# A change to a kernel

A Trainium2 kernel in Tile for eight cores. Each change is traced through the code before it is run; then its result is given, and at the end why.

## The inputs

From the reference program:

~~~python
D_MODEL = 1024
BATCH = 1
SEQ = 1024
DEPTH = 2
N_MIXERS = 2
N_LRU = (DEPTH + 1) // 2
N_FOX = DEPTH // 2
D_RNN = D_MODEL
LRU_BLOCKS = 16
LRU_BLOCK_DIM = D_RNN // LRU_BLOCKS
CONV_WIDTH = 4
LRU_C = 8.0
N_HEADS = 16
HEAD_DIM = D_MODEL // N_HEADS
Q_BLOCK = 128
D_FF = 4 * D_MODEL
EPS = 1e-6
NEG_INF = -1e30
kernel_name = "hawk_fox_interleaved_trunk"
_drawn_inputs = setup_float32
def setup_float32(seed: int = 0) -> dict:
    key = jax.random.key(0)
    ks = jax.random.split(key, 20)
    f32 = jnp.float32
    nrm = lambda k, shape, fan_in: jax.random.normal(k, shape, f32) * (fan_in ** -0.5)
    a0 = jax.random.uniform(ks[12], (N_LRU, D_RNN), f32, minval=0.9, maxval=0.999)
    return {
        "x": jax.random.normal(ks[0], (BATCH, SEQ, D_MODEL), f32),
        "mix_norm": 1.0 + 0.02 * jax.random.normal(ks[1], (DEPTH, D_MODEL), f32),
        "mlp_norm": 1.0 + 0.02 * jax.random.normal(ks[2], (DEPTH, D_MODEL), f32),
        "mlp_w1": nrm(ks[3], (DEPTH, D_MODEL, D_FF), D_MODEL),
        "mlp_w2": nrm(ks[4], (DEPTH, D_FF, D_MODEL), D_FF),
        "lru_w_in": nrm(ks[5], (N_LRU, D_MODEL, 2 * D_RNN), D_MODEL),
        "lru_conv_w": nrm(ks[6], (N_LRU, CONV_WIDTH, D_RNN), CONV_WIDTH),
        "lru_conv_b": 0.02 * jax.random.normal(ks[7], (N_LRU, D_RNN), f32),
        "lru_w_r": nrm(ks[8], (N_LRU, LRU_BLOCKS, LRU_BLOCK_DIM, LRU_BLOCK_DIM), LRU_BLOCK_DIM),
        "lru_b_r": 0.1 * jax.random.normal(ks[9], (N_LRU, LRU_BLOCKS, LRU_BLOCK_DIM), f32),
        "lru_w_i": nrm(ks[10], (N_LRU, LRU_BLOCKS, LRU_BLOCK_DIM, LRU_BLOCK_DIM), LRU_BLOCK_DIM),
        "lru_b_i": 0.1 * jax.random.normal(ks[11], (N_LRU, LRU_BLOCKS, LRU_BLOCK_DIM), f32),
        "lru_lambda": jnp.log(a0) - jnp.log1p(-a0),
        "lru_w_out": nrm(ks[13], (N_LRU, D_RNN, D_MODEL), D_RNN),
        "fox_w_in": nrm(ks[14], (N_FOX, D_MODEL, 3 * D_MODEL + N_HEADS), D_MODEL),
        "fox_b_f": jax.random.uniform(ks[15], (N_FOX, N_HEADS), f32, minval=1.0, maxval=6.0),
        "fox_q_gain": 1.0 + 0.02 * jax.random.normal(ks[16], (N_FOX, HEAD_DIM), f32),
        "fox_k_gain": 1.0 + 0.02 * jax.random.normal(ks[17], (N_FOX, HEAD_DIM), f32),
        "fox_w_out": nrm(ks[18], (N_FOX, D_MODEL, D_MODEL), D_MODEL),
    }
def setup_float32(seed=0):
    import zlib
    import numpy as np
    out = dict(_drawn_inputs(seed))
    spreads = {}
    factors = {'mix_norm': 4.195,
     'lru_b_r': 5.683,
     'lru_b_i': 3.745,
     'fox_q_gain': 8.0,
     'fox_k_gain': 8.0,
     'mlp_norm': 3.873}
    for name, (base, spread) in spreads.items():
        noise = np.random.default_rng([zlib.crc32(name.encode()), seed]).standard_normal(out[name].shape)
        drawn = base * np.exp(spread * noise) if base else spread * noise
        out[name] = __import__('jax').numpy.asarray(drawn.astype(out[name].dtype))
    for name, factor in factors.items():
        out[name] = (out[name] * factor).astype(out[name].dtype)
    return out
def setup_inputs():
    return {k: jnp.asarray(v).astype(jnp.bfloat16) for k, v in setup_float32(0).items()}
~~~

## The kernel

This version passes the check below. Lines that stand in the diff are not repeated here, as marked.

~~~python
import numpy as np
import ml_dtypes
import concourse.bass as bass
import concourse.tile as tile
from concourse import mybir
BF = mybir.dt.bfloat16
F32 = mybir.dt.float32
AF = mybir.ActivationFunctionType
OP = mybir.AluOpType
AX = mybir.AxisListType
P = 128
S = 1024
CHUNKS = ((0, 256), (256, 768), (768, 1024))
ALL8 = ("core_a", "core_b", "hbm")
GROUPS = [list(range(8))]
def input_shard_spec():
    return {
        "x": (None, None, ALL8),
        "mix_norm": (None, ALL8),
        "mlp_norm": (None, ALL8),
        "mlp_w1": (None, None, ALL8),
        "mlp_w2": (None, ALL8, None),
        "lru_conv_w": (None, None, ALL8),
        "lru_conv_b": (None, ALL8),
        "lru_w_r": (None, ALL8, None, None),
        "lru_b_r": (None, ALL8, None),
        "lru_w_i": (None, ALL8, None, None),
        "lru_b_i": (None, ALL8, None),
        "lru_lambda": (None, ALL8),
        "lru_w_out": (None, None, ALL8),
        "fox_b_f": (None, ALL8),
        "fox_w_out": (None, None, ALL8),
    }
def _consts():
    i = np.arange(P)
    ident = np.eye(P)
    blk = (i[:, None] // 64 == i[None, :] // 64).astype(np.float64)
    msk = np.where(i[None, :] > i[:, None], -1e30, 0.0)
    c = np.concatenate([ident, blk, msk], 1).astype(ml_dtypes.bfloat16)
    u = (i[:, None] <= i[None, :]).astype(np.float32)
    return c, u
def kernel(tc: tile.TileContext, ins: dict, outs: list) -> None:
    nc = tc.nc
    PE, V, A, G = nc.tensor, nc.vector, nc.scalar, nc.gpsimd
    out = outs[0][0]
    cdat, udat = _consts()
    cdram = nc.inline_tensor(cdat, name="cconst")
    udram = nc.inline_tensor(udat, name="uconst")
    x = ins["x"][0]
    with (
# ... lines 51 to 61 stand in the diff
            nc.sync.dma_start(out=xr[:, a:e, :], in_=xsrc[:, a:e, :])
        cc_t = wp.tile([P, 3 * P], BF, name="cc_t")
        nc.scalar.dma_start(out=cc_t[:], in_=cdram[:, :])
        ident, blkones, msk = cc_t[:, 0:P], cc_t[:, P:2 * P], cc_t[:, 2 * P:3 * P]
        vr0 = wp.tile([4, P], BF, name="vr0")
        G.dma_start(out=vr0[0:2, :], in_=ins["mix_norm"][:, :])
        G.dma_start(out=vr0[2:4, :], in_=ins["mlp_norm"][:, :])
        pid_s = nc.sync.partition_id()
        w_in = wp.tile([P, 8, 2, P], BF, name="w_in")
        wi = ins["lru_w_in"][0].rearrange("(k p) c -> p k c", p=P)
        nc.sync.dma_start(out=w_in[:, :, 1, :], in_=wi[:, :, bass.ds(pid_s * P + 1024, P)])
        nc.sync.dma_start(out=w_in[:, :, 0, :], in_=wi[:, :, bass.ds(pid_s * P, P)])
        vrow = wp.tile([32, P], BF, name="vrow")
        V.memset(vrow[:], 0.0)
        nc.sync.dma_start(out=vrow[0:4, :], in_=ins["lru_conv_w"][0])
        nc.sync.dma_start(out=vrow[4:5, :], in_=ins["lru_conv_b"][:, :])
        nc.sync.dma_start(out=vrow[5:6, :], in_=ins["lru_b_r"].rearrange("a b c -> a (b c)"))
        nc.sync.dma_start(out=vrow[6:7, :], in_=ins["lru_b_i"].rearrange("a b c -> a (b c)"))
        nc.sync.dma_start(out=vrow[7:8, :], in_=ins["lru_lambda"][:, :])
        for t in range(2):
            nc.sync.dma_start(out=vrow[8:9, t * 64:t * 64 + 64], in_=ins["fox_q_gain"][:, :])
            nc.sync.dma_start(out=vrow[9:10, t * 64:t * 64 + 64], in_=ins["fox_k_gain"][:, :])
        wri = wp.tile([P, 2, P], BF, name="wri")
        V.memset(wri[:], 0.0)
        for j, nm in enumerate(["lru_w_r", "lru_w_i"]):
            for t in range(2):
                G.dma_start(out=wri[t * 64:t * 64 + 64, j, t * 64:t * 64 + 64], in_=ins[nm][0, t])
        ut = wp.tile([P, P], F32, name="ut")
        bfb = wp.tile([P, 2], BF, name="bfb")
        lw_out = wp.tile([P, 8, P], BF, name="lw_out")
        w1 = [wp.tile([P, 8, 512], BF, name=f"w1_{l}") for l in range(2)]
        w2 = [wp.tile([P, 4, 1024], BF, name=f"w2_{l}") for l in range(2)]
        fq = wp.tile([P, 8, 2, P], BF, name="fq")
        fv = wp.tile([P, 8, 130], BF, name="fv")
        fw_out = wp.tile([P, 8, P], BF, name="fw_out")
        ut = wp.tile([P, P], F32, name="ut")
        bfb = wp.tile([P, 2], BF, name="bfb")
# ... lines 99 to 115 stand in the diff
            ld(ut[:], udram[:, :])
            ld(bfb[:], ins["fox_b_f"][0:1, :].to_broadcast((P, 2)))
# ... lines 118 to 132 stand in the diff
        V.memset(onec[:], 1.0)
        onesb = wp.tile([P, P], BF, name="onesb")
        V.memset(onesb[:], 1.0)
        onesf = wp.tile([P, P], F32, name="onesf")
        V.memset(onesf[:], 1.0)
        meanb = wp.tile([8, P], BF, name="meanb")
        V.memset(meanb[:], 2.0 ** -10)
        col = wp.tile([P, 16], F32, name="col")
        dcol = wp.tile([P, 8], F32, name="dcol")
        gcol = wp.tile([P, 4], F32, name="gcol")
        diag = wp.tile([P, 4, P], BF, name="diag")
        def cl(i):
            return col[:, i:i + 1]
        g_mix, g_mlp = [gcol[:, i:i + 1] for i in (0, 1)], [gcol[:, i:i + 1] for i in (2, 3)]
        convb = cl(4)
        br2, bi2, gq, gk = (dcol[:, i:i + 1] for i in range(4))
        Lh, nLh, L1 = (dcol[:, i:i + 1] for i in (5, 6, 7))
        def softplus_neg(dst, src, shape):
            n1 = ap.tile(shape, F32, tag="sp1", name="sp1")
            n2 = ap.tile(shape, F32, tag="sp2", name="sp2")
            V.tensor_scalar(out=n1[:], in0=src, scalar1=-1.0, scalar2=None, op0=OP.mult)
            V.tensor_tensor(out=n1[:], in0=n1[:], in1=src, op=OP.min)
            A.activation(out=n1[:], in_=n1[:], func=AF.Exp)
            A.activation(out=n1[:], in_=n1[:], func=AF.Ln, bias=onec[:])
            V.tensor_scalar(out=n2[:], in0=src, scalar1=0.0, scalar2=None, op0=OP.min)
            V.tensor_tensor(out=dst, in0=n1[:], in1=n2[:], op=OP.subtract)
        def params0():
            cps = mm_ps([P, 4], BF)
            PE.transpose(out=cps[:], in_=vr0[:], identity=ident[0:4, 0:4])
            V.tensor_copy(out=gcol[:], in_=cps[:])
        def params1():
            cps = mm_ps([P, 32], BF)
            PE.transpose(out=cps[:], in_=vrow[:], identity=ident[0:32, 0:32])
            V.tensor_copy(out=col[:], in_=cps[:, 0:16])
            for k in range(4):
                V.tensor_scalar(out=diag[:, k, :], in0=ident, scalar1=cl(k), scalar2=None, op0=OP.mult)
            V.tensor_scalar(out=dcol[:, 0:2], in0=col[:, 5:7], scalar1=0.5, scalar2=None, op0=OP.mult)
            V.tensor_scalar(out=dcol[:, 2:3], in0=cl(8), scalar1=125.0, scalar2=None, op0=OP.mult)
            V.tensor_scalar(out=dcol[:, 3:4], in0=cl(9), scalar1=1000.0, scalar2=None, op0=OP.mult)
            softplus_neg(dcol[:, 4:5], cl(7), [P, 1])
            V.tensor_scalar(out=dcol[:, 5:6], in0=dcol[:, 4:5], scalar1=-4.0, scalar2=None, op0=OP.mult)
            V.tensor_scalar(out=dcol[:, 6:7], in0=dcol[:, 4:5], scalar1=4.0, scalar2=None, op0=OP.mult)
            V.tensor_scalar(out=dcol[:, 7:8], in0=dcol[:, 4:5], scalar1=-8.0, scalar2=None, op0=OP.mult)
        bufY = bp.tile([P, 8, S], BF, name="bufY")
        bufX = bp.tile([P, 8, S], BF, name="bufX")
        bufG = bp.tile([P, 8, 8, P], BF, name="bufG")
        ssb = [bp.tile([8, S], BF, name=f"ssb{i}") for i in range(4)]
        res = bp.tile([P, S], F32, name="res")
        xb = bp.tile([P, 3 + S], BF, name="xb")
        hs = bp.tile([P, S], F32, name="hs")
        qA = bp.tile([P, S], BF, name="qA")
        qB = bp.tile([P, S], BF, name="qB")
        kA = bp.tile([P, S], BF, name="kA")
        kB = bp.tile([P, S], BF, name="kB")
# ... lines 187 to 207 stand in the diff
        ) as cc:
            sem_i = [0]
            def send(dst, src, acquire, **pat):
                sem = cc.sems[sem_i[0]]
                sem_i[0] += 1
                inc = cc.remote_dma_broadcast_einops(dst, src, remote_sem=sem, **pat)
                cc.wait_inc(sem, inc, acquire=[acquire])
            def allgather(buf, src, c):
                send(buf[:, :, csl(c)], src, buf[:, :, csl(c)], repeat="R p f -> S p R f")
            def send_xg(c, g):
                W = width(c)
# ... lines 219 to 228 stand in the diff
                PE.matmul(ps[:, 0:W], lhsT=onesb[:, 0:1], rhs=sq[:, 0:W], start=True, stop=True)
# ... lines 230 to 235 stand in the diff
                PE.matmul(pb[:, 0:W], lhsT=onesb[0:8, :], rhs=ssb[i][:, csl(c)], start=True, stop=True)
                r = ft()
                A.activation(out=r[:, 0:W], in_=pb[:, 0:W], func=AF.Ln, scale=1.0 / 1024, bias=epsc[:])
# ... lines 239 to 268 stand in the diff
                    PE.matmul(pb[:], lhsT=onesb[0:8, :], rhs=ssb[0][:, sl], start=True, stop=True)
                    A.activation(out=rb0[:, sl], in_=pb[:], func=AF.Ln, scale=1.0 / 1024, bias=epsc[:])
                    A.activation(out=rb0[:, sl], in_=rb0[:, sl], func=AF.Exp, scale=-0.5)
# ... lines 272 to 346 stand in the diff
                                      start=m == 0, stop=m == 3)
                    if (s0 // n) % 2:
# ... lines 349 to 355 stand in the diff
                ps = mm_ps()
                for R in range(8):
                    PE.matmul(ps[:, 0:W], lhsT=ident, rhs=bufY[:, R, csl(c)], start=R == 0, stop=R == 7)
                V.tensor_tensor(out=ps[:, 0:W], in0=ps[:, 0:W], in1=r2, op=OP.mult)
# ... lines 360 to 367 stand in the diff
                nb, b0 = W // P, a0 // P
                pcol = mm_ps([P, 4])
                for j in range(nb):
# ... lines 371 to 378 stand in the diff
                    b = b0 + j
                    ps = mm_ps([P, 130])
                    for k in range(8):
                        PE.matmul(ps[:], lhsT=bufX[:, k, b * P:(b + 1) * P], rhs=fv[:, k, :], start=k == 0, stop=k == 7)
                    V.scalar_tensor_tensor(out=fl[:, :, j], in0=ps[:, P:P + 2], scalar=rc[:, j:j + 1],
                                           in1=bfb[:], op0=OP.mult, op1=OP.add)
                    V.tensor_scalar(out=vt[:, b, :].rearrange("p (t c) -> p t c", t=2)[:, :, 0:64],
                                    in0=ps[:, 0:P].rearrange("p (t c) -> p t c", t=2),
# ... lines 387 to 398 stand in the diff
                    rr = ft()[:, 0:W]
                    A.activation(out=rr, in_=p2[:, 0:W], func=AF.Ln, bias=epsc[:])
                    A.activation(out=rr, in_=rr, func=AF.Exp, scale=-0.5)
                    for t, lo in ((tA, 0), (tB, 64)):
# ... lines 403 to 408 stand in the diff
                pcum = mm_ps([P, 2, nb])
                PE.matmul(pcum[:], lhsT=ut[:], rhs=lf[:], start=True, stop=False)
                PE.matmul(pcum[:], lhsT=onesf[:], rhs=lfp[:, :, b0:b0 + nb], start=False, stop=True)
                csp = ap.tile([P, 2, nb, 4], BF, tag="csp", name="csp")
                cr = ap.tile([P, 2, nb], F32, tag="cr", name="cr")
                V.memset(csp[:, :, :, 0], 1.0)
                V.tensor_copy(out=csp[:, :, :, 1], in_=pcum[:])
                V.tensor_tensor(out=cr[:], in0=pcum[:], in1=csp[:, :, :, 1], op=OP.subtract)
# ... lines 417 to 422 stand in the diff
                        PE.transpose(out=pa[lo:lo + 4, j * P:(j + 1) * P], in_=csp[:, t, j, :], identity=ident)
                V.tensor_copy(out=kA[64:68, csl(c)], in_=pa[64:68, 0:W])
# ... lines 425 to 430 stand in the diff
                nb, b0 = W // P, a0 // P
                npc = (e0 + 511) // 512
# ... lines 433 to 440 stand in the diff
                        for pc, c0 in enumerate(range(0, n, 512)):
                            c1 = min(c0 + 512, n)
                            s = mm_ps()
                            d1 = min(c1, n - P)
                            if d1 > c0:
                                PE.matmul(s[:, 0:d1 - c0], lhsT=ql, rhs=k[0:K, c0:d1], start=True, stop=True)
                            if c1 == n:
                                sd = s[:, d1 - c0:n - c0]
                                PE.matmul(sd, lhsT=ql, rhs=k[0:K, n - P:n], start=True, stop=False)
# ... lines 450 to 469 stand in the diff
                    dg = kb >= b0
                    d0 = off + P if dg else off
                    for hp in range(0, 2, pair):
                        st = mm_ps([P, pair, W])
                        pT = ap.tile([P, pair, W], BF, tag="pT", bufs=4, name="pT")
                        for i, (q, k, K, lo, t) in enumerate(heads[hp:hp + pair]):
                            kk = k[0:K, kb * P:(kb + 1) * P]
                            if dg:
                                PE.matmul(st[:, i, off:off + P], lhsT=kk, rhs=q[0:K, q0:q0 + P], start=True, stop=False)
                                PE.matmul(st[:, i, off:off + P], lhsT=msk, rhs=ident, start=False, stop=True)
# ... lines 480 to 517 stand in the diff
                lambda c: mix1_in(c),
                lambda c: fox_qkv(c),
                lambda c: attn(c),
                lambda c: proj(c, fw_out, g_mlp[1], 3),
# ... lines 522 to 530 stand in the diff
~~~

## The check

Each version is built for the chip and then run in the instruction-level simulator with its race detector on. The run must end, and the outputs must be finite and agree with the reference within bounds. A version can fail by a data race, a semaphore race, a deadlock, NaN or inf, wrong values, a read of memory that it has not written, or a refusal by the build. The simulator fills memory that was never written with NaN and refuses most reads of bytes that still belong to an earlier tile. Tile gives a tile its slot at its first write; tiles of one tag take their slots in the order in which the code first writes them, while other ready work may be reordered; a deadlock over slots is found when the kernel is built.

## Change 1, to the kernel above

~~~diff
--- before.py
+++ after.py
@@ -51,11 +51,11 @@
         tc.sbuf_pool(name="w", bufs=1) as wp,
         tc.sbuf_pool(name="big", bufs=1) as bp,
         tc.sbuf_pool(name="act", bufs=2) as ap,
-        tc.psum_pool(name="ps", bufs=6) as pp,
+        tc.psum_pool(name="ps", bufs=4) as pp,
         tc.psum_pool(name="ps2", bufs=1) as pp2,
     ):
-        def mm_ps(shape=None, dt=F32):
-            return pp.tile(shape or [P, 512], dt, tag="mm", name="mm")
+        def mm_ps(shape=None, dt=F32, tag="mm"):
+            return pp.tile(shape or [P, 512], dt, tag=tag, name="mm", bufs=2 if tag == "mlp" else 4)
         xr = bp.tile([P, 8, P], BF, name="xr")
         xsrc = x.rearrange("(b p) c -> p b c", p=P)
         for (a, e) in ((0, 2), (2, 8)):
@@ -99,17 +99,24 @@
         fw = ins["fox_w_in"][0].rearrange("(k p) c -> p k c", p=P)
         def ld(dst, src):
             nc.sync.dma_start(out=dst, in_=src)
+        def gate(ap_):
+            G.memset(ap_, 0.0)
         def load_lw():
+            gate(lw_out[0:1, 0, 0:1])
             ld(lw_out[:], ins["lru_w_out"][0].rearrange("(k p) c -> p k c", p=P))
         def load_w1(l):
             src = ins["mlp_w1"][l].rearrange("(k p) c -> p k c", p=P)
+            gate(w1[l][0:1, :, 0:1])
             for k in range(0, 8, 2):
                 ld(w1[l][:, k:k + 2, :], src[:, k:k + 2, :])
         def load_w2(l):
             src = ins["mlp_w2"][l].rearrange("(k p) c -> p k c", p=P)
+            gate(w2[l][0:1, :, 0:1])
             for k in range(4):
                 ld(w2[l][:, k, :], src[:, k, :])
         def load_fox():
+            gate(fv[0:1, 0, 0:1])
+            gate(fq[0:1, 0, :, 0:1])
             ld(fv[:, :, 0:P], fw[:, :, bass.ds(pid_s * P + 2048, P)])
             with nc.allow_non_contiguous_dma(reason="two forget columns"):
                 ld(fv[:, :, P:P + 2], fw[:, :, bass.ds(pid_s * 2 + 3072, 2)])
@@ -118,15 +125,17 @@
             for j in range(2):
                 ld(fq[:, :, j, :], fw[:, :, bass.ds(pid_s * P + 1024 * j, P)])
         def load_fw():
+            gate(fw_out[0:1, 0, 0:1])
             ld(fw_out[:], ins["fox_w_out"][0].rearrange("(k p) c -> p k c", p=P))
-        gates = {("lru", 0): [load_lw, lambda: load_w1(0)], ("lru", 1): [lambda: load_w2(0)],
-                 ("mlp0", 0): [load_fox], ("mlp0", 1): [load_fw, lambda: load_w1(1)],
-                 ("qkv", 0): [lambda: load_w2(1)]}
-        def gate_loads(key, inst):
+        gates = {("prep", 0): [load_lw, lambda: load_w1(0)], ("lru", 0): [lambda: load_w2(0)],
+                 ("proj1", 0): [load_fox], ("mlp0", 0): [load_fw, lambda: load_w1(1)],
+                 ("mix", 0): [lambda: load_w2(1)]}
+        def gate_loads(key):
             for f in gates.pop(key, []):
-                with tc.issue_after(inst.ins):
-                    f()
+                f()
         A.preload_act_table_set("natural_log_exp_and_others")
+        zt = wp.tile([P, 512], BF, name="zt")
+        V.memset(zt[:], 0.0)
         epsc = wp.tile([P, 1], F32, name="epsc")
         V.memset(epsc[:], 1e-6)
         onec = wp.tile([P, 1], F32, name="onec")
@@ -187,21 +196,25 @@
         vt = bp.tile([P, 8, 384], BF, name="vt")
         lfp = bp.tile([P, 2, 9], F32, name="lfp")
         def zero_init():
+            V.memset(lfp[:, :, 0:1], 0.0)
             V.memset(xb[:, 0:3], 0.0)
-            G.memset(vt[:], 1.0)
             for t in (qB, kB):
-                G.memset(t[0:64, :], 0.0)
+                V.memset(t[0:64, :], 0.0)
                 V.memset(t[0:4, :], 1.0)
             for t in (qA, kA):
+                V.memset(t[64:128, :], 0.0)
                 V.memset(t[64:68, :], 1.0)
-            V.memset(lfp[:, :, 0:1], 0.0)
+        def zero_init2():
+            G.memset(vt[:], 1.0)
+        def mmt(n, W):
+            return n * W * 0.263 / 512
         def csl(c):
             return slice(*CHUNKS[c])
         def width(c):
             return CHUNKS[c][1] - CHUNKS[c][0]
         def ft():
-            return ap.tile([P, 512], F32, tag="f", bufs=8, name="f")
-        with tc.collective(
+            return ap.tile([P, 512], F32, tag="f", bufs=9, name="f")
+        with tc.manual_schedule(), tc.collective(
             replica_groups=GROUPS,
             shared_outs=[b[:] for b in (bufY, bufX, bufG, *ssb)],
             sems=16 * len(CHUNKS),
@@ -219,10 +232,11 @@
                 xg = ap.tile([P, 512], BF, tag="xg", name="xg")
                 V.tensor_scalar(out=xg[:, 0:W], in0=res[:, csl(c)], scalar1=g, scalar2=None, op0=OP.mult)
                 allgather(bufX, xg[:, 0:W], c)
-            def send_x(i, c, g):
+            def send_x(i, c, g, pe):
                 W = width(c)
                 xn = res[:, csl(c)]
                 send_xg(c, g)
+                yield pe, 0.7 + 1.4 * W / 512
                 sq = ap.tile([P, 512], BF, tag="sq", name="sq")
                 A.activation(out=sq[:, 0:W], in_=xn, func=AF.Square)
                 ps = mm_ps([1, 512])
@@ -230,6 +244,7 @@
                 row = ap.tile([1, 512], BF, tag="row", name="row")
                 V.tensor_copy(out=row[:, 0:W], in_=ps[:, 0:W])
                 send(ssb[i][:, csl(c)], row[:, 0:W], ssb[i][:, csl(c)], repeat="R p f -> S (R p) f")
+                yield mmt(1, W), 1.6 + 2.0 * W / 512
             def rstd_bc(i, c, power):
                 W = width(c)
                 pb = mm_ps()
@@ -239,30 +254,46 @@
                 A.activation(out=r[:, 0:W], in_=r[:, 0:W], func=AF.Exp, scale=power)
                 return r[:, 0:W]
             rb0 = wp.tile([P, S], F32, name="rb0")
+            def warm(n):
+                pw = mm_ps(tag="mlp")
+                for _ in range(n):
+                    PE.matmul(pw[:], lhsT=zt[:, 0:P], rhs=zt[:], start=True, stop=True)
             def prep():
-                ssp = []
+                warm(5)
+                pt = mm_ps([P, S], BF)
+                for j in range(2):
+                    PE.transpose(out=pt[:, j * P:(j + 1) * P], in_=xr[:, j, :], identity=ident)
+                params0()
+                xg = [ap.tile([P, 512], BF, tag="xg0", bufs=3, name="xg0") for _ in CHUNKS]
+                def px(c):
+                    W = width(c)
+                    V.tensor_scalar(out=xg[c][:, 0:W], in0=pt[:, csl(c)], scalar1=g_mix[0], scalar2=None, op0=OP.mult)
+                    allgather(bufX, xg[c][:, 0:W], c)
+                px(0)
+                for j in range(2, 8):
+                    PE.transpose(out=pt[:, j * P:(j + 1) * P], in_=xr[:, j, :], identity=ident)
+                warm(2)
+                px(1)
+                sq = ap.tile([P, S], BF, tag="hid512", bufs=1, name="sq0")
+                pz = []
                 for i in range(2):
-                    ps = mm_ps([P, 512], BF)
-                    for j in range(4):
-                        PE.transpose(out=ps[:, j * P:(j + 1) * P], in_=xr[:, i * 4 + j, :], identity=ident)
                     sl = slice(i * 512, (i + 1) * 512)
-                    V.tensor_copy(out=res[:, sl], in_=ps[:])
-                    sq = ap.tile([P, 512], BF, tag="sq", name="sq")
-                    A.activation(out=sq[:], in_=res[:, sl], func=AF.Square)
-                    pz = mm_ps([1, 512])
-                    PE.matmul(pz[:], lhsT=onesb[:, 0:1], rhs=sq[:], start=True, stop=True)
-                    ssp.append(pz)
-                    if i == 0:
-                        params0()
-                        send_xg(0, g_mix[0])
+                    A.activation(out=sq[:, sl], in_=pt[:, sl], func=AF.Square)
+                    z = mm_ps([1, 512])
+                    PE.matmul(z[:], lhsT=onesb[:, 0:1], rhs=sq[:, sl], start=True, stop=True)
+                    pz.append(z)
+                    warm(2)
                 row = ap.tile([1, S], BF, tag="row0", bufs=1, name="row0")
-                for i in range(2):
-                    V.tensor_copy(out=row[:, i * 512:(i + 1) * 512], in_=ssp[i][:])
+                V.tensor_copy(out=row[:, 0:512], in_=pz[0][:])
+                A.copy(out=row[:, 512:1024], in_=pz[1][:])
                 send(ssb[0][:], row[:], ssb[0][:], repeat="R p f -> S (R p) f")
-                for c in range(1, len(CHUNKS)):
-                    send_xg(c, g_mix[0])
+                px(2)
+                V.tensor_copy(out=res[:, 0:512], in_=pt[:, 0:512])
+                A.copy(out=res[:, 512:1024], in_=pt[:, 512:1024])
+                gate_loads(("prep", 0))
                 params1()
-                zero_init()
+                warm(2)
+            def rb_all():
                 for i in range(2):
                     sl = slice(i * 512, (i + 1) * 512)
                     pb = mm_ps()
@@ -272,75 +303,83 @@
             def lru(c):
                 a0, e0 = CHUNKS[c]
                 W = e0 - a0
+                w = W / 512
                 px = mm_ps()
                 for k in range(8):
                     PE.matmul(px[:, 0:W], lhsT=w_in[:, k, 1, :], rhs=bufX[:, k, csl(c)], start=k == 0, stop=k == 7)
+                if c == 0:
+                    rb_all()
                 rb = rb0[:, csl(c)]
-                i = V.tensor_tensor(out=xb[:, 3 + a0:3 + e0], in0=px[:, 0:W], in1=rb, op=OP.mult)
-                gate_loads(("lru", c), i)
+                V.tensor_tensor(out=xb[:, 3 + a0:3 + e0], in0=px[:, 0:W], in1=rb, op=OP.mult)
+                yield mmt(8, W), 0.2 + 0.6 * (c == 0)
                 pg = mm_ps()
                 for k in range(8):
                     PE.matmul(pg[:, 0:W], lhsT=w_in[:, k, 0, :], rhs=bufX[:, k, csl(c)], start=k == 0, stop=k == 7)
                 pc = mm_ps()
                 for k in range(4):
                     PE.matmul(pc[:, 0:W], lhsT=diag[:, k, :], rhs=xb[:, a0 + k:a0 + k + W], start=k == 0, stop=k == 3)
-                xct = ap.tile([P, 512], BF, tag="xc", name="xc")
+                xct = ap.tile([P, 512], BF, tag="xc", bufs=3, name="xc")
                 xc = xct[:, 0:W]
                 V.tensor_scalar(out=xc, in0=pc[:, 0:W], scalar1=convb, scalar2=None, op0=OP.add)
-                gate = ap.tile([P, 512], BF, tag="gate", name="gate")
+                gate = ap.tile([P, 512], BF, tag="gate", bufs=3, name="gate")
                 gate = gate[:, 0:W]
-                gs = ft()[:, 0:W]
+                gs = ap.tile([P, 512], F32, tag="gs", name="gs")[:, 0:W]
                 V.tensor_tensor(out=gs, in0=pg[:, 0:W], in1=rb, op=OP.mult)
                 pr = mm_ps()
                 PE.matmul(pr[:, 0:W], lhsT=wri[:, 0, :], rhs=xc, start=True, stop=True)
                 pi = mm_ps()
                 PE.matmul(pi[:, 0:W], lhsT=wri[:, 1, :], rhs=xc, start=True, stop=True)
-                tr, ti, tt, a2, a, u = (ft()[:, 0:W] for _ in range(6))
+                yield mmt(14, W), 0.3
+                tr, ti, tt, a2 = (ft()[:, 0:W] for _ in range(4))
+                a, u = tr, ti
                 A.activation(out=gate, in_=gs, func=AF.Gelu_apprx_tanh)
                 A.activation(out=tr, in_=pr[:, 0:W], func=AF.Tanh, scale=0.5, bias=br2)
                 A.activation(out=ti, in_=pi[:, 0:W], func=AF.Tanh, scale=0.5, bias=bi2)
-                last = A.activation(out=tt, in_=tr, func=AF.Tanh, scale=nLh, bias=nLh)
-                with tc.issue_after(last.ins):
-                    pre = A.preload_act_table_set("natural_log_exp_and_others")
-                with tc.issue_after(pre.ins):
-                    A.activation(out=a2, in_=tr, func=AF.Exp, scale=L1, bias=L1)
-                    A.activation(out=a, in_=tr, func=AF.Exp, scale=Lh, bias=Lh)
-                    V.scalar_tensor_tensor(out=u, in0=ti, scalar=1.0, in1=xc, op0=OP.add, op1=OP.mult)
-                    V.scalar_tensor_tensor(out=a2, in0=a2, scalar=1.0, in1=tt, op0=OP.add, op1=OP.mult)
-                    V.tensor_scalar(out=a2, in0=a2, scalar1=1e-19, scalar2=None, op0=OP.max)
-                    A.activation(out=a2, in_=a2, func=AF.Ln)
-                    A.activation(out=a2, in_=a2, func=AF.Exp, scale=0.5)
+                A.activation(out=tt, in_=tr, func=AF.Tanh, scale=nLh, bias=nLh)
+                V.scalar_tensor_tensor(out=u, in0=ti, scalar=1.0, in1=xc, op0=OP.add, op1=OP.mult)
+                yield 0, 1.6 + 2 * w
+                A.preload_act_table_set("natural_log_exp_and_others")
+                A.activation(out=a2, in_=tr, func=AF.Exp, scale=L1, bias=L1)
+                V.scalar_tensor_tensor(out=a2, in0=a2, scalar=1.0, in1=tt, op0=OP.add, op1=OP.mult)
+                V.tensor_scalar(out=a2, in0=a2, scalar1=1e-19, scalar2=None, op0=OP.max)
+                A.activation(out=a, in_=tr, func=AF.Exp, scale=Lh, bias=Lh)
+                A.activation(out=a2, in_=a2, func=AF.Ln)
+                A.activation(out=a2, in_=a2, func=AF.Exp, scale=0.5)
+                yield 0, 1.6 + 2.5 * w
                 V.scalar_tensor_tensor(out=u, in0=u, scalar=0.5, in1=a2, op0=OP.mult, op1=OP.mult)
                 V.tensor_tensor_scan(out=hs[:, csl(c)], data0=a, data1=u,
                                      initial=0.0 if c == 0 else hs[:, a0 - 1:a0], op0=OP.mult, op1=OP.add)
-                y = ap.tile([P, 512], BF, tag="y", name="y")
+                y = ap.tile([P, 512], BF, tag="y", bufs=2, name="y")
                 V.tensor_tensor(out=y[:, 0:W], in0=gate, in1=hs[:, csl(c)], op=OP.mult)
                 allgather(bufY, y[:, 0:W], c)
+                gate_loads(("lru", c))
+                yield 0, 2.6 + 5.0 * w
             def proj(c, w, g, ssi):
                 W = width(c)
                 ps = mm_ps()
                 for k in range(8):
                     PE.matmul(ps[:, 0:W], lhsT=w[:, k, :], rhs=bufY[:, k, csl(c)], start=k == 0, stop=k == 7)
                 V.tensor_tensor(out=res[:, csl(c)], in0=ps[:, 0:W], in1=res[:, csl(c)], op=OP.add)
-                send_x(ssi, c, g)
+                yield from send_x(ssi, c, g, mmt(8, W))
+                gate_loads((f"proj{ssi}", c))
             def mlp(l, c):
                 W = width(c)
                 n = 512 // W
-                hid = ap.tile([P, 4, 512], BF, tag="hid", name="hid")
+                hid = ap.tile([P, 4, W], BF, tag=f"hid{W}", bufs=1, name="hid")
                 for m0 in range(0, 4, n):
-                    ps = mm_ps([P, n, W])
+                    ps = mm_ps([P, n, W], tag="mlp")
                     for m in range(n):
                         for k in range(8):
                             PE.matmul(ps[:, m, :], lhsT=w1[l][:, k, (m0 + m) * P:(m0 + m + 1) * P],
                                       rhs=bufX[:, k, csl(c)], start=k == 0, stop=k == 7)
                     r = ap.tile([P, n, W], BF, tag="relu", name="relu")
-                    i = A.activation(out=r[:], in_=ps[:], func=AF.Square)
-                    gate_loads((f"mlp{l}", c), i)
+                    A.activation(out=r[:], in_=ps[:], func=AF.Square)
                     V.scalar_tensor_tensor(out=hid[:, m0:m0 + n, 0:W], in0=ps[:], scalar=0.0, in1=r[:],
                                            op0=OP.is_gt, op1=OP.mult)
-                rs = ap.tile([P, 8, 512], BF, tag="rs", name="rs")
+                    yield mmt(8, 512), 1.0 * (m0 + n == 4)
+                rs = ap.tile([P, 8, W], BF, tag=f"rs{W}", bufs=1, name="rs")
                 for s0 in range(0, 8, n):
-                    ps = mm_ps([P, n, W])
+                    ps = mm_ps([P, n, W], tag="mlp")
                     for s in range(n):
                         for m in range(4):
                             PE.matmul(ps[:, s, :], lhsT=w2[l][:, m, (s0 + s) * P:(s0 + s + 1) * P], rhs=hid[:, m, 0:W],
@@ -349,7 +388,11 @@
                         A.copy(out=rs[:, s0:s0 + n, 0:W], in_=ps[:])
                     else:
                         V.tensor_copy(out=rs[:, s0:s0 + n, 0:W], in_=ps[:])
+                    if s0 + n < 8:
+                        yield mmt(4, 512), 0
                 send(bufY[:, :, csl(c)], rs[:, :, 0:W], bufY[:, :, csl(c)], rearrange="R p S f -> S p R f")
+                gate_loads((f"mlp{l}", c))
+                yield mmt(4, 512), 2.6 + 4.0 * W / 512
             def mlp_sum(l, c, out_ap, ssi):
                 W = width(c)
                 r2 = rstd_bc(ssi, c, -1.0)
@@ -360,8 +403,9 @@
                 V.tensor_tensor(out=out_ap, in0=ps[:, 0:W], in1=res[:, csl(c)], op=OP.add)
             def mix1_in(c):
                 mlp_sum(0, c, res[:, csl(c)], 1)
-                send_x(2, c, g_mix[1])
-            heads = ((qA, kA, 68, 64, 0), (qB, kB, P, 0, 1))
+                yield from send_x(2, c, g_mix[1], mmt(9, width(c)))
+                gate_loads(("mix", c))
+            heads = ((qA, kA, P, 64, 0), (qB, kB, P, 0, 1))
             def fox_qkv(c):
                 a0, e0 = CHUNKS[c]
                 W = e0 - a0
@@ -371,8 +415,7 @@
                     PE.matmul(pcol[:, j:j + 1], lhsT=ssb[2][:, (b0 + j) * P:(b0 + j + 1) * P],
                               rhs=onesb[0:8, 0:1], start=True, stop=True)
                 rc = ap.tile([P, 4], F32, tag="rc", name="rc")
-                i = A.activation(out=rc[:, 0:nb], in_=pcol[:, 0:nb], func=AF.Ln, scale=1.0 / 1024, bias=epsc[:])
-                gate_loads(("qkv", c), i)
+                A.activation(out=rc[:, 0:nb], in_=pcol[:, 0:nb], func=AF.Ln, scale=1.0 / 1024, bias=epsc[:])
                 A.activation(out=rc[:, 0:nb], in_=rc[:, 0:nb], func=AF.Exp, scale=-0.5)
                 fl = ap.tile([P, 2, nb], F32, tag="fl", name="fl")
                 for j in range(nb):
@@ -387,12 +430,14 @@
                                     scalar1=rc[:, j:j + 1], scalar2=None, op0=OP.mult)
                 lf = ap.tile([P, 2, nb], F32, tag="lf", name="lf")
                 softplus_neg(lf[:], fl[:], [P, 2, nb])
+                yield nb * 0.6, 0
                 for j, (tA, tB, gc) in enumerate(((qA, qB, gq), (kA, kB, gk))):
                     ps = mm_ps()
                     for k in range(8):
                         PE.matmul(ps[:, 0:W], lhsT=fq[:, k, j, :], rhs=bufX[:, k, csl(c)], start=k == 0, stop=k == 7)
                     sq = ap.tile([P, 512], BF, tag="sq", name="sq")
                     A.activation(out=sq[:, 0:W], in_=ps[:, 0:W], func=AF.Square, scale=125.0)
+                    yield mmt(8, W), 0.4 + W / 1024
                     p2 = mm_ps()
                     PE.matmul(p2[:, 0:W], lhsT=blkones, rhs=sq[:, 0:W], start=True, stop=False)
                     PE.matmul(p2[:, 0:W], lhsT=meanb[:], rhs=ssb[2][:, csl(c)], start=False, stop=True)
@@ -403,6 +448,7 @@
                         V.scalar_tensor_tensor(out=t[lo:lo + 64, csl(c)], in0=ps[lo:lo + 64, 0:W],
                                                scalar=gc[lo:lo + 64, :], in1=rr[lo:lo + 64, :],
                                                op0=OP.mult, op1=OP.mult)
+                    yield mmt(2, W), 0
                 for j in range(nb):
                     b = b0 + j
                     V.tensor_tensor(out=lfp[:, :, b + 1:b + 2], in0=lfp[:, :, b:b + 1], in1=lf[:, :, j:j + 1], op=OP.add)
@@ -417,6 +463,7 @@
                 V.tensor_copy(out=csp[:, :, :, 2], in_=cr[:])
                 V.tensor_tensor(out=cr[:], in0=cr[:], in1=csp[:, :, :, 2], op=OP.subtract)
                 V.tensor_copy(out=csp[:, :, :, 3], in_=cr[:])
+                yield 0.1, 1.2
                 pa = mm_ps([P, 512], BF)
                 for t, lo in ((0, 64), (1, 0)):
                     for j in range(nb):
@@ -425,6 +472,7 @@
                 V.tensor_copy(out=kB[0:4, csl(c)], in_=pa[0:4, 0:W])
                 V.memset(qA[64:65, csl(c)], 0.0)
                 V.memset(qB[0:1, csl(c)], 0.0)
+                yield nb * 0.3, 1.0
             def attn(c):
                 a0, e0 = CHUNKS[c]
                 W = e0 - a0
@@ -433,8 +481,8 @@
                 nm = ap.tile([P, 2, nb, npc], F32, tag="nm", name="nm")
                 if npc > 1:
                     V.memset(nm[:], 3e38)
-                for (q, k, K, lo, t) in heads:
-                    for j in range(nb):
+                for j in range(nb):
+                    for (q, k, K, lo, t) in heads:
                         b = b0 + j
                         n = (b + 1) * P
                         ql = q[0:K, b * P:(b + 1) * P]
@@ -450,20 +498,37 @@
                                 PE.matmul(sd, lhsT=ident, rhs=msk, start=False, stop=True)
                             V.tensor_reduce(out=nm[:, t, j, pc:pc + 1], in_=s[:, 0:c1 - c0], axis=AX.X, op=OP.max,
                                             negate=True)
+                        yield 0.07 * (b + 2), 0.08 * b
                 negm = ap.tile([P, 2, nb], BF, tag="negm", name="negm")
                 if npc > 1:
                     V.tensor_reduce(out=negm[:], in_=nm[:], axis=AX.X, op=OP.min)
                 else:
                     V.tensor_copy(out=negm[:], in_=nm[:, :, :, 0])
+                yield 0, 0.8
                 pa = mm_ps([P, 512], BF)
                 for (q, k, K, lo, t) in heads:
                     for j in range(nb):
                         PE.transpose(out=pa[lo:lo + 1, j * P:(j + 1) * P], in_=negm[:, t, j:j + 1], identity=ident)
                 V.tensor_copy(out=qA[64:65, csl(c)], in_=pa[64:65, 0:W])
                 A.copy(out=qB[0:1, csl(c)], in_=pa[0:1, 0:W])
+                yield 0.2 * nb, 0.4 + W / 1000
                 po = [pp2.tile([P, 512], F32, tag=f"O{t}", name=f"O{t}") for t in range(2)]
                 nk = e0 // P
                 pair = 2 if W <= 256 else 1
+                LOOK = 2
+                def pv(kb, hp, pT):
+                    off = max(kb * P, a0) - a0
+                    dg = kb >= b0
+                    d0 = off + P if dg else off
+                    for i, (q, k, K, lo, t) in enumerate(heads[hp:hp + pair]):
+                        vl = vt[:, kb, t * P:(t + 1) * P]
+                        if dg:
+                            PE.matmul(po[t][:, off:off + P], lhsT=vl, rhs=pT[:, i, off:off + P], start=kb == 0,
+                                      stop=True, skip_group_check=True)
+                        if d0 < W:
+                            PE.matmul(po[t][:, d0:W], lhsT=vl, rhs=pT[:, i, d0:W], start=kb == 0, stop=False,
+                                      skip_group_check=True)
+                pend = []
                 for kb in range(nk):
                     q0 = max(kb * P, a0)
                     off = q0 - a0
@@ -480,38 +545,41 @@
                             if d0 < W:
                                 PE.matmul(st[:, i, d0:W], lhsT=kk, rhs=q[0:K, a0 + d0:e0], start=True, stop=True)
                         A.activation(out=pT[:, :, off:W], in_=st[:, :, off:W], func=AF.Exp)
-                        for i, (q, k, K, lo, t) in enumerate(heads[hp:hp + pair]):
-                            vl = vt[:, kb, t * P:(t + 1) * P]
-                            if dg:
-                                PE.matmul(po[t][:, off:off + P], lhsT=vl, rhs=pT[:, i, off:off + P], start=kb == 0,
-                                          stop=True, skip_group_check=True)
-                            if d0 < W:
-                                PE.matmul(po[t][:, d0:W], lhsT=vl, rhs=pT[:, i, d0:W], start=kb == 0, stop=False,
-                                          skip_group_check=True)
+                        pend.append((kb, hp, pT))
+                        if len(pend) > LOOK:
+                            pv(*pend.pop(0))
+                        yield mmt(2, 2 * (W - off) if pair == 2 else W - off), 0.1
+                while pend:
+                    pv(*pend.pop(0))
+                    yield mmt(1, W), 0.2
                 rl = ft()
                 A.activation(out=rl[0:64, 0:W], in_=po[0][64:128, 0:W], func=AF.Ln)
                 A.activation(out=rl[64:128, 0:W], in_=po[1][0:64, 0:W], func=AF.Ln)
                 A.activation(out=rl[:, 0:W], in_=rl[:, 0:W], func=AF.Exp, scale=-1.0)
-                o = ap.tile([P, 512], BF, tag="o", name="o")
+                o = ap.tile([P, 512], BF, tag="o", bufs=1, name="o")
                 V.tensor_tensor(out=o[0:64, 0:W], in0=po[0][0:64, 0:W], in1=rl[0:64, 0:W], op=OP.mult)
                 V.tensor_tensor(out=o[64:128, 0:W], in0=po[1][64:128, 0:W], in1=rl[64:128, 0:W], op=OP.mult)
                 allgather(bufY, o[:, 0:W], c)
+                yield 0, 2.6 + 6.0 * W / 512
             def finish(c):
                 a0, e0 = CHUNKS[c]
                 W = e0 - a0
                 nb, b0 = W // P, a0 // P
-                xf = ap.tile([P, 512], BF, tag="xf", name="xf")
+                xf = ap.tile([P, 512], BF, tag="xf", bufs=1, name="xf")
                 mlp_sum(1, c, xf[:, 0:W], 3)
+                yield mmt(9, W), 0.8 + 1.2 * W / 512
                 ps = mm_ps([P, nb, P], BF)
                 for j in range(nb):
                     PE.transpose(out=ps[:, j, :], in_=xf[:, j * P:(j + 1) * P], identity=ident)
-                xo = ap.tile([P, nb, P], BF, tag="xo", name="xo")
+                xo = ap.tile([P, nb, P], BF, tag="xo", bufs=1, name="xo")
                 V.tensor_copy(out=xo[:], in_=ps[:])
                 gs = bufG[:, b0:b0 + nb, :, :]
                 send(gs, xo[:], gs, repeat="R p j c -> S p j R c")
                 nc.sync.dma_start(out=out.rearrange("(b p) c -> p b c", p=P)[:, b0:b0 + nb, :],
                                   in_=gs.rearrange("p j r c -> p j (r c)"))
-            stages = [
+                yield 0.3, 0
+            names = ["lru", "projL", "mlp0", "mix", "qkv", "attn", "projF", "mlp1", "fin"]
+            runs = [
                 lambda c: lru(c),
                 lambda c: proj(c, lw_out, g_mlp[0], 1),
                 lambda c: mlp(0, c),
@@ -522,9 +590,40 @@
                 lambda c: mlp(1, c),
                 lambda c: finish(c),
             ]
-            rank = [2, 0, 4, 0, 2, 3, 0, 4, 0]
-            nch = len(CHUNKS)
+            nst, nch = len(runs), len(CHUNKS)
+            zero_init()
             prep()
-            order = sorted((s + c, rank[s], c, s) for c in range(nch) for s in range(len(stages)))
-            for _, _, c, s in order:
-                stages[s](c)
+            zero_init2()
+            state = [dict(s=0, g=runs[0](c), u=0, ready=0.0) for c in range(nch)]
+            def allowed(c):
+                if c == 0 or state[c]["s"] >= nst:
+                    return state[c]["s"] < nst
+                me, pr = state[c], state[c - 1]
+                if names[me["s"]] == "lru":
+                    return pr["s"] > 0 or pr["u"] > me["u"]
+                if names[me["s"]] in ("qkv", "attn"):
+                    return pr["s"] > names.index("qkv")
+                return True
+            t = 0.0
+            while any(st["s"] < nst for st in state):
+                cand = [c for c in range(nch) if allowed(c)]
+                ready = [c for c in cand if state[c]["ready"] <= t]
+                if not ready:
+                    t1 = min(state[c]["ready"] for c in cand)
+                    if t1 - t > 1.2:
+                        warm(int((t1 - t - 0.6) / 0.43))
+                    t = t1
+                    continue
+                c = min(ready, key=lambda c: (names[state[c]["s"]][:3] == "mlp", state[c]["s"], c))
+                st = state[c]
+                try:
+                    pe, lat = next(st["g"])
+                except StopIteration:
+                    st["s"] += 1
+                    st["u"] = 0
+                    if st["s"] < nst:
+                        st["g"] = runs[st["s"]](c)
+                    continue
+                st["u"] += 1
+                t += pe
+                st["ready"] = t + lat
~~~

### Trace

1. Hunks, in order.
 - `pp` gets two tags: "mm" with 4 banks and "mlp" with 2. `pp2` keeps O0 and O1.
 - `gate` puts GpSimd memsets on weight corners before their loads, and the load keys move.
 - `zt` is new. `zero_init` is split, and qA/kA rows 64 to 127 are zeroed.
 - `ft` has 9 buffers, and `tc.manual_schedule()` is entered.
 - `send_x`, `lru`, `proj`, `mlp`, `mix1_in`, `fox_qkv`, `attn` and `finish` become generators.
 - `prep` reads x from one PSUM tile `pt`; `rb_all` moves into `lru`.
 - `hid{W}` and `rs{W}` have one buffer each, and "hid512" is shared with `sq0`.
 - `heads` uses K = P for qA. `pv` trails by `LOOK = 2`.
 - A build-time loop over t, ready and s interleaves the three chunks.

2. PSUM space: 4 + 2 + 1 + 1 = 8 banks, the number the Trainium skill's PSUM page gives. `pt` is [128, 1024] bf16, 2048 bytes, one bank. It closes.

3. Does K = P read unwritten rows of qA/kA? `V.memset(t[64:128, :], 0.0)` covers rows 64 to 127, and rows 0 to 63 come from `fox_qkv`. The ones in rows 64:68 are written after it. Closed by that memset. `vt` gets its ones in `zero_init2`, before `fox_qkv`; `zt` is memset before `warm`.

4. Do the gates damage weights? `gate(w1[l][0:1, :, 0:1])` writes cells that the following `ld` overwrites, an overlap Tile orders. GpSimd writes only SBUF. Closed.

5. `prep` in "mm": `pt`, `cps`, z0 and z1 are four tiles. `pt` is last read by the copies to `res`, before `params1` takes another. `warm` uses "mlp". Closed.

6. With a manual schedule, each engine's stream follows the written order, so the loop has to be run. `mmt(8,256)` = 1.05 and `mmt(8,512)` = 2.10. The pick is the least (is mlp, s, c) among ready chunks.
 - c0 lru A ends at t 1.05, c1 A 3.16, c0 B 5.00, c1 B 8.68, c0 C 8.68 (ready 11.28), c2 A 9.73.
 - pr and pi of c0 stay live during c1 B, where pg and pc are read before pr and pi are taken. Their readers need no later matmul. Closed.
 - c2 has u = 5, as c1 does, so it cannot leave lru before c1 does.

7. Can c2 write `hid256` while c0 still needs it? c0 starts mlp0 at 24.9. After the proj steps of c1 and c2, c0's second w1 step ends at 32.27, ready at 33.27. c2 is ready for mlp0 only at 35.26. From 33.27 c0's four w2 steps have zero latency and the lower c, so they finish at 37.48. c2 starts near 47.2. Closed by that order.

8. Middle part: c0 runs qkv from about 50.4 and attn from 60.2. c0's last O read is written near 74. c1 enters qkv at 79.5. Is O0/O1 shared between c0 and c1? c0's use is over by then. Closed.

9. Next pair, c1 and c2. c1's qkv ends at 91.72 (ready 92.72). c2 finished mix at 84.60 and is held only by `pr["s"] > names.index("qkv")`. Once c1 enters attn, the test is true for c2's qkv and stays true for its attn. Nothing makes c2's attn wait for the end of c1's.

10. Step counts in attn.
 - c1 (W 512, nb 4, nk 6, pair 1): 8 score steps, negm, pa, 12 st steps, 2 drains, end. The first `pv` is in st step 3.
 - c2 (W 256, nb 2, nk 8, pair 2): 4 score steps, negm, pa, 8 st steps. The first `pv` is also in st step 3, its ninth step.

11. Times:
 - c2's qkv (s = 4) goes ahead of c1's attn (s = 5). c2 reaches attn at about 105, when c1 has done 4 score steps; c0's mlp1 filled many of the gaps.
 - c1 S5 105.3, c2 S1 105.9, c1 S6 106.3, c0 mlp 107.3, c1 S7 107.8, c2 S2 108.4, c1 S8 108.9, c2 S3 109.5.
 - c1 negm 109.5, c2 S4 110.7, c1 pa 111.5 (ready 112.4), c2 negm 111.5, c0 fin 113.1.
 - c1 st1 113.6, c2 pa 114.0, c1 st2 114.6, c1 st3 115.4 with its first write of O0.
 - c2 st1 115.9, c1 st4 116.4, c2 st2 117.0, c1 st5 117.5, then c2 st3 with `pv`.
 Could c1's lower c keep c2 out? Each c1 st step yields latency 0.1, so c1 is never ready the moment it yields, and c2 runs. c1 still has 7 st steps and two drains; the margin is many steps, not rounding.

12. What does that `pv` need? `po = [pp2.tile([P, 512], F32, tag=f"O{t}", ...)]` has `bufs=1`. c2's tile takes its slot at its first write, `PE.matmul(po[t][:, d0:W], ... start=kb == 0`. c1's tile holds the slot until the `rl` activations and the `o` multiplies have read it. Those need c1's remaining `pv` matmuls, which are written later on the same PE stream. The manual schedule keeps each engine's stream in the written order (step 6), so c1's `pv` cannot pass c2's. PE waits for the release, and the release waits for PE. The cycle does not depend on run-time timing.

13. Does any other place fail first? `rb_all` writes `rb0` before `lru` reads it. `xg0` has three buffers for three chunks. In fox_qkv, `ps` waits on `p2` from the same generator, with one qkv at a time, so four banks suffice. SBUF grows by little. No earlier certain fault is found.

14. Forecast: the slot cycle on O0/O1 between c1 and c2 is certain on the written order and is found when the kernel is built. The remaining doubt is whether the manual schedule really keeps PE in written order, and the hand-run clock.

Verdict before the run: it deadlocks (chance of passing: 14 in 100).

### Result

The version deadlocked.

~~~text
concourse.bass_interp.DeadlockException: Deadlock detected!
Tile f_381 (needed by I-429, InstActivation from kernel.py::342) is waiting for a slot of tag 'f' (without tag= or offset=, a tile's tag is its name) of pool 'act' (bufs=9); all of that tag's slots are held by f_359, f_360, f_362, f_378, f_379, f_380, f_417, f_418, f_419.
If the tiles on a line above must be live at the same time, raise bufs= for their tag or give some of them another tag.
Core 0, ins I-430, InstTensorScalarPtr from kernel.py::343 deadlocked waiting for instruction I-429, InstActivation from kernel.py::342 to complete in instruction I-430
Core 0, ins I-431, InstTensorScalarPtr from kernel.py::344 deadlocked waiting for instruction I-430, InstTensorScalarPtr from kernel.py::343 to complete in instruction I-431
Core 0, ins I-432, InstActivation from kernel.py::345 deadlocked waiting for instruction I-429, InstActivation from kernel.py::342 to complete in instruction I-432
Core 0, ins I-433, InstActivation from kernel.py::346 deadlocked waiting for instruction I-431, InstTensorScalarPtr from kernel.py::344 to complete in instruction I-433
Core 0, ins I-433, InstActivation from kernel.py::346 deadlocked waiting for instruction I-432, InstActivation from kernel.py::345 to start in instruction I-433
Core 0, ins I-434, InstActivation from kernel.py::347 deadlocked waiting for instruction I-433, InstActivation from kernel.py::346 to complete in instruction I-434
Core 0, ins I-437, InstTensorScalarPtr from kernel.py::349 deadlocked waiting for instruction I-431, InstTensorScalarPtr from kernel.py::344 to start in instruction I-437
Core 0, ins I-438, InstTensorScalarPtr from kernel.py::350 deadlocked waiting for instruction I-437, InstTensorScalarPtr from kernel.py::349 to complete in instruction I-438
Core 0, ins I-440, InstTensorTensor from kernel.py::353 deadlocked waiting for instruction I-438, InstTensorScalarPtr from kernel.py::350 to complete in instruction I-440
[cut]
~~~

## Trying a fix

Tag 'f' has 9 buffers, and `lru` takes four per chunk. By the build-time clock c0 writes `a2` at 11.77, c2 writes tr, ti, tt at 12.07, and c1 reaches its `a2` (f_381, I-429) at 13.33. Held are three tiles of c0 (f_359, f_360, f_362), three of c1 (f_378 to f_380) and three of c2 (f_417 to f_419). c0's freeing reads, I-437 and I-438, are written later, at 14.62. `range(4)` under this interleave set it off. A repair must supply a slot without a cycle; tag "gs" is idle then, so `a2` fits without extra SBUF. The O0/O1 cycle of trace steps 9 to 12 is the same slip, so attn must wait for the preceding chunk's attn.

~~~diff
--- before.py
+++ after.py
@@ -331,5 +331,6 @@
                 PE.matmul(pi[:, 0:W], lhsT=wri[:, 1, :], rhs=xc, start=True, stop=True)
                 yield mmt(14, W), 0.3
-                tr, ti, tt, a2 = (ft()[:, 0:W] for _ in range(4))
+                tr, ti, tt = (ft()[:, 0:W] for _ in range(3))
+                a2 = ap.tile([P, 512], F32, tag="gs", name="gs")[:, 0:W]
                 a, u = tr, ti
                 A.activation(out=gate, in_=gs, func=AF.Gelu_apprx_tanh)
@@ -603,5 +604,5 @@
                     return pr["s"] > 0 or pr["u"] > me["u"]
                 if names[me["s"]] in ("qkv", "attn"):
-                    return pr["s"] > names.index("qkv")
+                    return pr["s"] > me["s"]
                 return True
             t = 0.0
~~~

Tag 'f' now needs at most three tiles for each of three chunks, which is its 9. In "gs", c2's `gs` is read at 12.07, before c1's `a2` at 13.33; c0's `a2` is freed at 14.62 and c2's first write comes at 14.67, so two buffers suffice, though that order is narrow. No buffer is added. Attn on O0/O1 becomes serial. The later interleave may hide another slot cycle, which is the main doubt. Chance of passing: 72 in 100.

The patched version passed the check.

The run confirms that both edits together build and pass; the patched version was not run on a chip. It does not test the attn edit alone, nor prove the O0/O1 cycle. Moving `a2` cures the fault. The attn edit orders more than needed: it gives up overlapping c2's score steps with c1's attn. In "`range(4)` under this interleave set it off" the interleave is the part that counts: `lru` took more 'f' tiles before, `range(6)` and `gs`, out of 8 buffers.

## Why change 1 failed

A tile waits for a slot whose holders must be released first. Under a manual schedule, if the releasing instructions, or ones that they need, are written behind the waiting one on its engine, or behind work that depends on it, no slot can come free. The rule follows from the message's chain of waits. In the kernel before the change each `lru(c)` and each `attn(c)` was written in one piece, so an earlier chunk's last uses stood before the next chunk's first writes.

The same rule applies to O0 and O1, whose tiles have one buffer each: the next chunk's first `pv` must not be written on PE ahead of a `pv` of the chunk before, since that chunk's last reads need all of its `pv` matmuls. No run showed that second cycle.

On a chip. The build stops while the instructions are being ordered, so no program exists and nothing reaches a chip.

The trace in hindsight. Right forecast, wrong cause: step 12 decided on O0/O1, while the message stops at tag 'f', in `lru`, which is written far earlier. Step 1 noted "`ft` has 9 buffers" but no step counted them; step 6 stopped short of c2's third step.

Step 13, "No earlier certain fault is found": nine 'f' slots are full after c2's third step, and c1's fourth needs a tenth.

Step 7, "four w2 steps have zero latency": three do; the last yields 2.6 + 2.0 = 4.6.

The O0/O1 cycle was not run. The patched version rules it out by holding c2's attn until c1 has left attn. The result settles step 14's doubt only in part: I-437 is held for I-431 to start, which shows written order on the Vector engine; no printed line shows it for PE.

To carry over. When whole stages become interleaved generator steps under a manual schedule, run the loop from the start and, at each first write, count the live tiles of every tag against `bufs`, SBUF tags as well as PSUM ones. Where a tag is full, check that what frees a slot is not written behind the waiting instruction or its dependents.
